# A change to a kernel

A Trainium2 kernel in Tile. Each change is traced through the code before it is run; then its result is given, and at the end why.

## The inputs

From the reference program:

~~~python
D_MODEL = 1024
BATCH = 1
SEQ = 256
DEPTH = 1
PLE_DIM = 256
N_DIFF_HEADS = 8
DIFF_HEAD_DIM = 64
DIFF_V_DIM = 2 * DIFF_HEAD_DIM
N_RET_HEADS = 4
RET_KEY_DIM = 128
RET_VAL_DIM = 2 * RET_KEY_DIM
D_FF = 4 * D_MODEL
Q_BLOCK = 128
RET_CHUNK = 128
EPS = 1e-6
DIFF_QK_W = N_DIFF_HEADS * 2 * DIFF_HEAD_DIM
DIFF_V_W = N_DIFF_HEADS * DIFF_V_DIM
RET_QK_W = N_RET_HEADS * RET_KEY_DIM
RET_V_W = N_RET_HEADS * RET_VAL_DIM
IN_SPLITS = (DIFF_QK_W, DIFF_QK_W, DIFF_V_W,
             RET_QK_W, RET_QK_W, RET_V_W, RET_V_W,
             D_MODEL, D_MODEL)
D_IN = sum(IN_SPLITS)
D_MIX = D_MODEL
MLA_HEADS = 8
MLA_NOPE = 64
MLA_ROPE = 32
MLA_V = 64
MLA_Q_RANK = 384
MLA_KV_RANK = 256
ROPE_BASE = 10000.0
MOBA_HEADS = 8
MOBA_HEAD_DIM = 64
MOBA_BLOCK = 256
MOBA_TOPK = 3
D_FF_2 = 2816
FFN_RES = 0.5
NEG_INF = -1e30
IN_SPLITS_2 = (MLA_Q_RANK, MLA_KV_RANK, MLA_ROPE,
             MOBA_HEADS * MOBA_HEAD_DIM, MOBA_HEADS * MOBA_HEAD_DIM, MOBA_HEADS * MOBA_HEAD_DIM)
def setup_inputs(seed=0):
    out = dict(first_inputs(seed))
    for name, value in second_inputs(seed + 1).items():
        if name != "x":
            out[name + "_2"] = value
    return out
def setup_inputs(seed=0):
    import zlib
    import numpy as np
    out = dict(_drawn_inputs(seed))
    spreads = {}
    factors = {'g_mix': 2.747,
     'lam_k1': 4.012,
     'lam_q2': 4.191,
     'g_diff_sub': 6.138,
     'g_ret_sub': 8.0,
     'g_mlp': 3.106,
     'g_ple': 200.0,
     'ffn1_norm_2': 6.52,
     'mix_norm_2': 6.453,
     'mla_q_norm_2': 8.0,
     'mla_kv_norm_2': 8.0,
     'ffn2_norm_2': 7.572,
     'final_norm_2': 20.45}
    for name, (base, spread) in spreads.items():
        noise = np.random.default_rng([zlib.crc32(name.encode()), seed]).standard_normal(out[name].shape)
        drawn = base * np.exp(spread * noise) if base else spread * noise
        out[name] = __import__('jax').numpy.asarray(drawn.astype(out[name].dtype))
    for name, factor in factors.items():
        out[name] = (out[name] * factor).astype(out[name].dtype)
    return out
~~~

## The kernel

This version passes the check below. Parts that the changes do not touch are left out, as marked.

~~~python
import math
from collections import deque
from contextlib import ExitStack
import numpy as np
import concourse.bacc as bacc
import concourse.bass as bass
import concourse.tile as tile
from concourse import mybir
from concourse.bass_utils import run_bass_kernel_spmd
F32 = mybir.dt.float32
F32R = mybir.dt.float32r
I32 = mybir.dt.int32
AF = mybir.ActivationFunctionType
OP = mybir.AluOpType
AX = mybir.AxisListType
S = 256
D = 1024
EPS = 1e-6
BIG = 1e32
LAM_INIT = 0.8 - 0.6 * math.exp(0.0)
SLOPES = [2.0 ** -(h + 1) for h in range(8)]
MLA_SCALE = 96.0 ** -0.5
RET_SCALE = 128.0 ** -0.5
N_RAW = 3
N_HL = 5
N_R = 12
L_PLE = 2
L_MIX = 3
L_FFN = 3
Y1 = 2
Y2 = 2
Y3 = 1
N_WARM = 6
N_L = 4
N_P = 2
N_F = 10
class Pair:
    def __init__(self, hi, lo):
        self.hi, self.lo = hi, lo
class Banks:
    def __init__(self, ps, name):
        self.tiles = [ps.tile([128, 512], F32, name=f"{name}_{b}") for b in range(2)]
    def __getitem__(self, key):
        return self.tiles[key[1]][(key[0],) + key[2:]]
class Net:
    def __init__(self, nc, tc, ctx, I, out):
        self.nc, self.tc, self.I, self.out = nc, tc, I, out
        self.sb = ctx.enter_context(tc.tile_pool(name="sb", bufs=1))
        self.tmp = ctx.enter_context(tc.tile_pool(name="tmp", bufs=2))
        self.ps = ctx.enter_context(tc.tile_pool(name="ps", bufs=1, space=bass.MemoryType.PSUM))
        ctx.enter_context(tc.manual_schedule())
        self.raw = [self.sb.tile([128, 2048], F32, name=f"raw{i}") for i in range(N_RAW)]
        self.wh = [self.sb.tile([128, 1024], F32R, name=f"wh{i}") for i in range(N_HL)]
        self.wl = [self.sb.tile([128, 1024], F32R, name=f"wl{i}") for i in range(N_HL)]
        self.rfree = deque(self.sb.tile([128, 1024], F32R, name=f"r{i}") for i in range(N_R))
        self.ffree = deque(self.sb.tile([128, 1024], F32, name=f"f{i}") for i in range(N_F))
        self.G = [Banks(self.ps, f"g{i}") for i in range(2)]
        self.B01 = Banks(self.ps, "b01")
        self.B2 = self.ps.tile([128, 512], F32, name="b2")
        self.B3 = self.ps.tile([128, 512], F32, name="b3")
        self.ng = 0
        self.nsmall = 0
        self.pieces = []
        self.units = []
        self.queue = deque()
        self.active = []
        self.wait = 0
        self.held = set()
        self.Lfree = deque(self.sb.tile([128, 2, 384], F32, name=f"L{i}") for i in range(N_L))
        self.pfree = deque(self.sb.tile([128, 2, 384], F32, name=f"pT{i}") for i in range(N_P))
    def R(self):
        self.minr = min(getattr(self, "minr", 99), len(self.rfree) - 1)
        return self.rfree.popleft()
    def Fs(self):
        self.minf = min(getattr(self, "minf", 99), len(self.ffree) - 1)
        return self.ffree.popleft()
    def freeR(self, *ts):
        self.rfree.extend(ts)
    def freeF(self, *ts):
        self.ffree.extend(ts)
    def small(self, n, dt=F32):
        self.nsmall += 1
        return self.sb.tile([128, n], dt, name=f"sm{self.nsmall}")
    def few(self, n, dt=F32):
        return self.tmp.tile([128, 8], dt, name="few", tag="few", bufs=96)[:, :n]
    def pair(self, n):
        hs = [self.R() for _ in range((n + 3) // 4)]
        ls = [self.R() for _ in range((n + 3) // 4)]
        p = Pair([hs[t // 4][:, t % 4 * 256:t % 4 * 256 + 256] for t in range(n)],
                 [ls[t // 4][:, t % 4 * 256:t % 4 * 256 + 256] for t in range(n)])
        p.slots = hs + ls
        p.hs, p.ls = hs, ls
        return p
    def mm(self, out, a, b, start, stop):
        self.nc.tensor.matmul(out, a, b, start=start, stop=stop, skip_group_check=True)
    def mm3(self, out, ah, al, bh, bl, start, stop):
        self.mm(out, ah, bh, start, False)
        self.mm(out, ah, bl, False, False)
        self.mm(out, al, bh, False, stop)
    def tr(self, out, a, n=128):
        self.nc.tensor.transpose(out, a, self.ident[:n, :n])
    def act(self, out, a, f=AF.Copy, **k):
        self.nc.scalar.activation(out, a, f, **k)
    def tt(self, out, a, b, op):
        self.nc.vector.tensor_tensor(out, a, b, op=op)
    def ts(self, out, a, s1, s2, op0, op1=None):
        if op1 is None:
            self.nc.vector.tensor_scalar(out, a, s1, None, op0=op0)
        else:
            self.nc.vector.tensor_scalar(out, a, s1, s2, op0=op0, op1=op1)
    def stt(self, out, a, s, b, op0, op1):
        self.nc.vector.scalar_tensor_tensor(out, a, s, b, op0=op0, op1=op1)
    def sub_hi(self, lo, z, hi):
        self.tt(lo, z, hi.bitcast(F32), OP.subtract)
# ... lines 115 to 138 left out
    def piece(self, parts, units):
        p = len(self.pieces)
        self.pieces.append(parts)
        for i, (off, size, u) in enumerate(units):
            u["piece"], u["off"], u["size"] = p, off, size
            u["last"] = i == len(units) - 1
            self.units.append(u)
    def dma_piece(self, p, part=None):
        if p >= len(self.pieces):
            return
        raw = self.raw[p % N_RAW]
        for src, off, a, pitch, c0, n in self.pieces[p]:
            dst = raw[:, off:off + a * pitch].rearrange("p (a b) -> p a b", b=pitch)[:, :, c0:c0 + n]
            k = slice(0, a) if part is None else slice(part * (a // 2), (part + 1) * (a // 2))
            self.nc.sync.dma_start(dst[:, k, :], src[:, k, :])
    def wsrc(self, j):
        u = self.units[j]
        n = u["size"]
        return (self.raw[u["piece"] % N_RAW][:, u["off"]:u["off"] + n],
                self.wh[j % N_HL][:, :n], self.wl[j % N_HL][:, :n])
    def split_hi(self, upto):
        while self.nhi <= min(upto, len(self.units) - 1):
            src, hi, _ = self.wsrc(self.nhi)
            self.act(hi, src)
            self.nhi += 1
    def split_lo(self, upto):
        while self.nlo <= min(upto, len(self.units) - 1):
            src, hi, lo = self.wsrc(self.nlo)
            self.sub_hi(lo, src, hi)
            u = self.units[self.nlo]
            if u["last"]:
                self.dma_piece(u["piece"] + N_RAW)
            self.nlo += 1
    @staticmethod
    def wap(w, r0, nk, c0, n):
        return w[r0:r0 + 128 * nk, c0:c0 + n].rearrange("(k p) n -> p k n", p=128)
    def unit(self, pe, pre=None, post=None):
        return {"pe": pe, "pre": pre, "post": post}
    def run_units(self):
        held = deque()
        for i, u in enumerate(self.units):
            self.at = i
# ... lines 181 to 189 left out
            if u["post"]:
                held.append(u["post"])
            while held and (self.xstat or not getattr(held[0], "scaled", False)):
                held.popleft()()
    def launch(self, gen, gap=1, when=None):
        self.queue.append((gen, gap, when, self.at + 2))
    def step(self):
        for g in list(self.active):
            try:
                next(g)
            except StopIteration:
                self.active.remove(g)
        self.wait -= 1
        while self.queue and self.wait <= 0:
# ... lines 204 to 208 left out
            next(gen)
            self.active.append(gen)
    def now(self, gen):
        self.active.append(gen)
    def want(self, *banks):
        while self.held & set(banks):
            yield
    def get(self, free):
        while not free:
            yield
        return free.popleft()
    def drain(self, cond):
        n = 0
        while not cond():
            self.at += 1
            self.step()
            n += 1
            assert n < 200, "tasks do not end"
        self.drained = getattr(self, "drained", 0) + n
    def ws_pe(self, outs, act, kts, first, last, n=512):
        def pe(hi, lo):
            js, ts = range(len(kts)), range(n // 128)
            for j, t in ([(j, t) for t in ts for j in js] if last else [(j, t) for j in js for t in ts]):
                c = slice(j * n + t * 128, j * n + t * 128 + 128)
                a, kt = act(), kts[j]
                self.mm3(outs()[t], hi[:, c], lo[:, c], a.hi[kt], a.lo[kt],
                         first and j == 0 and t % 2 == 0, last and j == len(kts) - 1)
        return pe
    def as_pe(self, outs, act, kts, n, first, last, blocks=(0, 1)):
        def pe(hi, lo):
            a = act()
            for j, kt in enumerate(kts):
                for b in blocks:
                    t = slice(b * 128, b * 128 + 128)
                    c = slice(j * n, j * n + n)
                    o = outs()[b]
                    self.mm(o, a.hi[kt][:, t], hi[:, c], first and j == 0, False)
                    self.mm(o, a.hi[kt][:, t], lo[:, c], False, False)
                    self.mm(o, a.lo[kt][:, t], hi[:, c], False, last and j == len(kts) - 1)
        return pe
    def gemm(self, w, act, c0, kind, post, kts=range(8), r0=0, pre=None, n=512, scaled=False, per=None, halves=False):
        kts = list(kts)
        st = {}
        def begin():
            if pre:
                pre()
            st["g"] = self.G[self.ng % 2]
            self.ng += 1
        def outs():
            g = st["g"]
            if kind == "ws":
                return [g[:, t // 2, t % 2 * 256:t % 2 * 256 + 256] for t in range(4)]
            return [g[:, b, :n] for b in range(2)]
        def end():
            post(st["g"])
        end.scaled = scaled
        if halves:
            for h in range(2):
                def outs2(h=h):
                    return [st["g"][:, h, t * 256:t * 256 + 256] for t in range(2)]
                def end2(h=h):
                    post(st["g"], h)
                end2.scaled = scaled
                us = []
                for i in range(2):
                    f = self.ws_pe(outs2, act, kts[4 * i:4 * i + 4], i == 0, i == 1, 256)
                    us.append((1024 * i, 1024, self.unit(f, begin if h == i == 0 else None, end2 if i else None)))
                self.piece([(self.wap(w, r0 + 128 * kts[0], 8, c0 + 256 * h, 256), 0, 8, 256, 0, 256)], us)
            return
        per = per or (2 if n > 256 else 4)
        units = []
        for i in range(0, len(kts), per):
            ks = kts[i:i + per]
            first, last = i == 0, i + per >= len(kts)
            f = (self.ws_pe(outs, act, ks, first, last) if kind == "ws"
                 else self.as_pe(outs, act, ks, n, first, last))
            units.append((ks, self.unit(f, begin if first else None, end if last else None)))
        for i in range(0, len(units), 2):
            two = units[i:i + 2]
            ks = [k for u in two for k in u[0]]
            us, off = [], 0
            for kk, u in two:
                us.append((off, len(kk) * n, u))
                off += len(kk) * n
            self.piece([(self.wap(w, r0 + 128 * ks[0], len(ks), c0, n), 0, len(ks), n, 0, n)], us)
    def prologue(self):
        nc, sb, I = self.nc, self.sb, self.I
        x = I["x"]
        xt = [self.Fs(), self.Fs()]
        def load_x(h):
            for b in range(2):
                c = slice(h * 512, h * 512 + 512)
                nc.sync.dma_start(xt[b][:, c], x[0, b * 128:b * 128 + 128, c])
# ... lines 302 to 305 left out
        rows0 = sb.tile([8, 128], F32, name="rows0")
        rows = sb.tile([62, 128], F32, name="rows")
        def load_gain(name, n, dst):
            nc.sync.dma_start(dst, bass.AP(tensor=I[name].tensor, offset=I[name].offset, ap=[[128, n], [1, 128]]))
# ... lines 310 to 325 left out
        self.ones = sb.tile([128, 128], F32, name="ones")
        nc.gpsimd.memset(self.ones, 1.0)
        self.ident = sb.tile([128, 128], F32, name="ident")
# ... lines 329 to 331 left out
        self.g = sb.tile([128, 70], F32, name="gains")
        self.rb = sb.tile([128, 256], F32, name="rb")
        self.rb1 = sb.tile([128, 256], F32, name="rb1")
        self.diag = sb.tile([128, 2, 128], F32, name="diag")
        self.acc = [sb.tile([128, 256], F32, name=f"acc{i}") for i in range(2)]
# ... lines 337 to 340 left out
        gm = self.gc("g_mix")
        banks = [self.B01[:, 0], self.B01[:, 1], self.B2, self.B3] + [self.G[1][:, i % 2, i // 2 * 256:] for i in range(4)]
        def warm(n):
            for _ in range(n):
                self.mm(self.G[0][:, 0, 0:128], self.ones, self.ones, True, True)
        def transposes(ts):
            for t in ts:
                for b in range(2):
                    self.tr(banks[t][:, b * 128:b * 128 + 128], xt[b][:, t * 128:t * 128 + 128])
        warm(4)
        transposes(range(2))
        nc.tensor.transpose(self.B3[:, 504:512], rows0, self.ident[:8, :8])
        self.act(self.g[:, 0:8], self.B3[:, 504:512])
        transposes(range(2, 4))
        transposes(range(4, 8))
        warm(N_WARM)
        self.nhi = self.nlo = 0
        for t in range(8):
# ... lines 359 to 393 left out
    def gc(self, name):
        r0 = self.gcol[name][0]
        return lambda t: self.g[:, r0 + t:r0 + t + 1]
    def rest_of_prologue(self):
        nc, sb, I = self.nc, self.sb, self.I
        s1, s2 = self.Fs(), self.Fs()
        self.dm = sb.tile([128, 384], F32, name="dm")
# ... lines 401 to 409 left out
        self.pt = sb.tile([128, 2, 256], F32, name="p_tok")
# ... lines 411 to 436 left out
        self.decay = sb.tile([128, 4, 384], F32, name="decay")
# ... lines 438 to 441 left out
    def positions(self):
        nc, sb = self.nc, self.sb
# ... lines 444 to 446 left out
        P = self.I["positions_2"]
# ... lines 448 to 451 left out
        yield
        nc.vector.tensor_copy(pq, posc)
        nc.vector.tensor_copy(pk, posr)
        self.dm2, self.mask = self.decay[:, 0, :], self.decay[:, 1, :]
        for c, k, b in ((slice(0, 128), slice(0, 128), 0), (slice(128, 384), slice(0, 256), 1)):
# ... lines 457 to 477 left out
        self.CC = sb.tile([128, 2, 32], F32, name="rope_cos")
        self.SS = sb.tile([128, 2, 32], F32, name="rope_sin")
# ... lines 480 to 487 left out
    def causal(self, t, fill):
        for c in (slice(0, 128), slice(256, 384)):
            self.nc.gpsimd.affine_select(t[:, c], t[:, c], pattern=[[-1, 128]], compare_op=OP.is_ge, fill=fill,
                                         base=0, channel_multiplier=1)
    def make_diag(self, r=None):
        r = self.r if r is None else r
        for b in range(2):
            self.ts(self.diag[:, b, :], self.ident, r[:, b:b + 1], None, OP.mult)
    def bcast(self, rb):
        self.mm(self.B3[:, 256:512], self.ones, self.diag.rearrange("p a b -> p (a b)"), True, True)
        self.act(rb, self.B3[:, 256:512])
    def mean_sq(self, a, o):
        for b in range(2):
            self.mm(o[:, b:b + 1], a[:, b * 128:b * 128 + 128], self.mean_col, True, True)
# ... lines 502 to 520 left out
    def add_up(self, a, cs):
        for i, c in enumerate(cs[1:]):
            self.nc.gpsimd.tensor_tensor(a, a if i else cs[0], c, op=OP.add)
    def chain(self, ts, weighted=False, late=2):
# ... lines 525 to 527 left out
        for _ in range(late):
            yield
        yield from self.want("B3")
        o, ms = self.B3[:, 0:4], self.few(4)
        for i in range(2 if weighted else 1):
            self.mean_sq(self.acc[i], o[:, 2 * i:2 * i + 2])
# ... lines 534 to 541 left out
        yield
        yield from self.want("B3")
        self.bcast(self.rb)
        self.xstat = True
        if weighted:
            self.make_diag(self.r1)
            yield
            yield
            yield from self.want("B3")
            self.bcast(self.rb1)
            gf = self.gc("g_final")
# ... lines 553 to 558 left out
    def xtile(self, t):
        return self.xT[t // 4][:, t % 4 * 256:t % 4 * 256 + 256]
# ... lines 561 to 574 left out
    def group_tiles(c, h=None):
        return range(4 * c, 4 * c + 4) if h is None else range(4 * c + 2 * h, 4 * c + 2 * h + 2)
    def drop_x(self):
        if self.xn.slots:
            self.freeR(*self.xn.slots)
            self.xn.slots = []
    def lo_x(self, t, g):
        self.stt(self.nx.lo[t], self.xtile(t), g(t), self.nx.hi[t].bitcast(F32), OP.mult, OP.subtract)
    def rb2(self, rb=None):
        rb = self.rb if rb is None else rb
        return rb[:, None, :].to_broadcast([128, 2, 256])
    @staticmethod
    def v2(ap):
        return ap.rearrange("p (a b) -> p a b", b=256)
    def split2(self, zs, hi, lo):
        for _ in self.split2_later(zs, hi, lo):
            pass
    def split2_later(self, zs, hi, lo):
        cs = [slice(0, 512), slice(512, 1024)]
        for z, c in zip(zs, cs):
            self.act(hi[:, c], z)
        yield
        for z, c in zip(zs, cs):
            self.sub_hi(lo[:, c], z, hi[:, c])
    def ev_rows(self, g, scale=None):
        f = self.Fs()
        for b in range(2):
            z = self.v2(f[:, b * 512:b * 512 + 512])
            if scale is None:
                self.tt(z, self.v2(g[:, b]), self.rb2(), OP.mult)
            else:
                self.stt(z, self.v2(g[:, b]), scale, self.rb2(), OP.mult, OP.mult)
        return f
    def ev_tok(self, g, f=AF.Copy):
        s = self.Fs()
        for b in range(2):
            self.act(s[:, b * 512:b * 512 + 512], g[:, b], f, scale=self.r[:, b:b + 1])
        return s
    def block1_mix(self):
        w = self.I["w_in"][0]
        X = lambda: self.xn
        self.qa, self.ka, self.va = {}, {}, {}
        def qk(dst, key, c0, scale=None):
            def post(g):
                dst[key] = self.ev_rows(g, scale)
            self.gemm(w, X, c0, "ws", post, scaled=True)
        def vv(dst, key, c0, after=None):
            def post(g):
                dst[key] = self.ev_tok(g)
                if after:
                    after()
            self.gemm(w, X, c0, "as", post, scaled=True)
# ... lines 627 to 637 left out
        def heads(i):
            def go():
                self.dY[i] = self.Fs()
                if i == 0:
                    self.ya, self.yr = self.pair(8), self.pair(8)
                for l in range(4):
                    self.launch(self.diff_head(i, l), 3)
                self.launch(self.diff_norm(i), 1, lambda: self.dn[i] == 4)
            return go
# ... lines 647 to 652 left out
        def rets():
            for c in range(2):
                self.rY[c] = self.Fs()
            for h in range(4):
                self.launch(self.ret_head(h), 2)
            self.launch(self.ret_norm(), 1, lambda: self.rn == 4 and len(self.rg) == 2)
        vv(self.ret, "v1", 4608, rets)
        def gr(c):
            def post(g):
                self.rg[c] = self.ev_tok(g, AF.Silu)
            self.gemm(w, X, 5120 + 512 * c, "as", post)
# ... lines 664 to 668 left out
        def gate(key, c0, drop=False):
            def sigmoid(f):
                self.act(f, f, AF.Sigmoid)
                yield
            def post(g):
                self.gate[key] = self.ev_rows(g)
                self.now(sigmoid(self.gate[key]))
                if drop:
                    self.drop_x()
            self.gemm(w, X, c0, "ws", post)
# ... lines 679 to 683 left out
        def post_r(c):
            def post(g):
                f = self.gate["r", c]
                for b in range(2):
                    s = slice(b * 512, b * 512 + 512)
                    self.tt(f[:, s], f[:, s], g[:, b], OP.mult)
            return post
        def post_a(c):
            def post(g):
                f, a = self.gate["r", c], self.gate["a", c]
                hi, lo = self.mix.hs[c], self.mix.ls[c]
                for b in range(2):
                    s = slice(b * 512, b * 512 + 512)
                    self.tt(a[:, s], a[:, s], g[:, b], OP.mult)
                    self.tt(a[:, s], a[:, s], f[:, s], OP.add)
                self.split2([a[:, 0:512], a[:, 512:1024]], hi, lo)
                self.freeF(f, a)
                if c == 1:
                    self.freeR(*self.ya.slots, *self.yr.slots)
            return post
        def need(cond):
            return lambda: self.drain(cond)
        for c in range(2):
            self.gemm(self.I["w_branch_ret"][0], yr, 512 * c, "ws", post_r(c), pre=need(lambda: self.rfin))
        def need_a():
            self.drain(lambda: self.dfin[0] and self.dfin[1])
            if not hasattr(self, "mix"):
                self.mix = self.pair(8)
        for c in range(2):
            self.gemm(self.I["w_branch_diff"][0], ya, 512 * c, "ws", post_a(c), pre=need_a)
        def post_o(c):
            def post(g, h=None):
                def add(t):
                    i = t % 4
                    self.tt(self.xtile(t), self.xtile(t), g[:, i // 2, i % 2 * 256:i % 2 * 256 + 256], OP.add)
                ts = self.group_tiles(c, h)
                self.new_x(ts, add, self.gc("g_mlp"))
                if ts[-1] == 7:
                    self.freeR(*self.mix.slots)
                self.now(self.chain(ts))
            return post
        for c in range(2):
            self.gemm(self.I["w_out"][0], lambda: self.mix, 512 * c, "ws", post_o(c), halves=c == 1)
    def scores(self, q, k):
        for e in range(2):
            self.mm(self.B01[:, e, 0:128], q[e][:, 0:128], k[e][:, 0:128], True, True)
        for e in range(2):
            self.mm(self.B01[:, e, 128:384], q[e][:, 128:256], k[e], True, True)
    def softmax(self, logits, L):
        logits(L)
        nm, s, rs = self.few(4), self.few(4), self.few(4)
        for b, c in ((0, slice(0, 128)), (1, slice(128, 384))):
            self.nc.vector.tensor_reduce(nm[:, 2 * b:2 * b + 2], L[:, :, c], axis=AX.X, op=OP.max, negate=True)
        yield
        for b, c in ((0, slice(0, 128)), (1, slice(128, 384))):
            for e in range(2):
                i = 2 * b + e
                self.act(L[:, e, c], L[:, e, c], AF.Exp, bias=nm[:, i:i + 1], accum_out=s[:, i:i + 1])
        yield
        self.nc.vector.reciprocal(rs, s)
        return rs
    def probsT(self, ps, src, dst):
        for i in range(3):
            self.tr(ps[:, i * 128:i * 128 + 128], src[:, i * 128:i * 128 + 128])
        self.act(dst, ps[:, 0:384])
    def values(self, o, n, pT, v):
        for qb, ks in ((0, (0,)), (1, (0, 1))):
            for kb in ks:
                t = slice(qb * 128, qb * 128 + 128) if kb == 0 else slice(256, 384)
                self.mm(o[:, qb * n:qb * n + n], pT[:, t], v(kb), kb == 0, kb == qb)
    def diff_head(self, i, l):
# ... lines 755 to 757 left out
        L = yield from self.get(self.Lfree)
        yield from self.want("B01")
        self.scores([self.qa[i][r, c] for r in rows], [self.ka[i][r, c] for r in rows])
        def logits(L):
            for e in range(2):
                self.stt(L[:, e], self.dm, -SLOPES[h], self.B01[:, e, 0:384], OP.mult, OP.add)
        rs = yield from self.softmax(logits, L)
        rl = self.few(2)
        self.ts(rl, rs[:, 1::2], self.lam[:, 0:1], None, OP.mult)
        for b, cc in ((0, slice(0, 128)), (1, slice(128, 384))):
            self.ts(L[:, 1, cc], L[:, 1, cc], rl[:, b:b + 1], None, OP.mult)
            self.stt(L[:, 0, cc], L[:, 0, cc], rs[:, 2 * b:2 * b + 1], L[:, 1, cc], OP.mult, OP.subtract)
        yield
        yield
        pT = yield from self.get(self.pfree)
        yield from self.want("B2")
        self.probsT(self.B2, L[:, 0], pT[:, 0])
        self.Lfree.append(L)
        yield
        yield from self.want("B3")
        o = self.B3[:, 0:256]
        self.values(o, 128, pT[:, 0], lambda kb: self.va[i][:, kb * 512 + l * 128:kb * 512 + l * 128 + 128])
        self.pfree.append(pT)
        Y = self.dY[i][:, c]
        self.act(Y, o)
        junk = self.tmp.tile([128, 256], F32, name="jk", tag="jk", bufs=2)
        for b in range(2):
            bs = slice(b * 128, b * 128 + 128)
            self.act(junk[:, bs], Y[:, bs], AF.Square, accum_out=self.dss[i][:, 2 * l + b:2 * l + b + 1])
        self.dn[i] += 1
    def split_rows(self, o, g, hi, lo):
        for a, gc, h in zip(o, g, hi):
            self.act(h, a, scale=gc)
        yield
        for a, gc, h, l in zip(o, g, hi, lo):
            self.stt(l, a, gc, h.bitcast(F32), OP.mult, OP.subtract)
    def diff_norm(self, i):
        self.freeF(self.qa[i], self.ka[i], self.va[i])
        ms = self.few(8)
        self.ts(ms, self.dss[i], 1.0 / 128, EPS, OP.mult, OP.add)
        r = self.rsqrt(ms, 8, self.dss[i])
        yield
        Y = self.dY[i]
        for l in range(4):
            for b in range(2):
                s = Y[:, l * 256 + b * 128:l * 256 + b * 128 + 128]
                self.ts(s, s, r[:, 2 * l + b:2 * l + b + 1], None, OP.mult)
        yield
        yield
        for p in range(2):
            yield from self.want("B2")
            self.held.add("B2")
            for l in (2 * p, 2 * p + 1):
                for b in range(2):
                    self.tr(self.B2[:, l % 2 * 256 + b * 128:l % 2 * 256 + b * 128 + 128],
                            Y[:, l * 256 + b * 128:l * 256 + b * 128 + 128])
            t = 4 * i + 2 * p
            yield from self.split_rows([self.B2[:, 0:256], self.B2[:, 256:512]], [self.gd[:, 0:1]] * 2,
                                       self.ya.hi[t:t + 2], self.ya.lo[t:t + 2])
            self.held.remove("B2")
            yield
        self.freeF(Y)
        self.dfin[i] = True
    def ret_head(self, h):
        c = slice(h * 256, h * 256 + 256)
        q, k = self.ret["q"][:, c], self.ret["k"][:, c]
        p = self.B2
        pT = yield from self.get(self.pfree)
        yield from self.want("B2")
        self.mm(p[:, 0:256], k[:, 0:128], q, True, True)
        self.mm(p[:, 256:384], k[:, 128:256], q[:, 128:256], True, True)
        self.stt(pT[:, 0], p[:, 0:384], RET_SCALE, self.decay[:, h, :], OP.mult, OP.mult)
        yield
        yield
        yield from self.want("B3")
        o = self.B3
        v = self.ret[f"v{h // 2}"]
        self.values(o, 256, pT[:, 0], lambda kb: v[:, kb * 512 + h % 2 * 256:kb * 512 + h % 2 * 256 + 256])
        self.pfree.append(pT)
        Y = self.rY[h // 2][:, h % 2 * 512:h % 2 * 512 + 512]
        self.act(Y, o)
        junk = self.tmp.tile([128, 256], F32, name="jk", tag="jk", bufs=2)
        for b in range(2):
            self.act(junk, Y[:, b * 256:b * 256 + 256], AF.Square, accum_out=self.rss[:, 2 * h + b:2 * h + b + 1])
        self.rn += 1
    def ret_norm(self):
        self.freeF(*self.ret.values())
        ms = self.few(8)
        self.ts(ms, self.rss, 1.0 / 256, EPS, OP.mult, OP.add)
        r = self.rsqrt(ms, 8, self.rss)
        yield
        def scale(h):
            for b in range(2):
                s = self.rY[h // 2][:, h % 2 * 512 + b * 256:h % 2 * 512 + b * 256 + 256]
                g = self.rg[h // 2][:, b * 512 + h % 2 * 256:b * 512 + h % 2 * 256 + 256]
                self.stt(s, s, r[:, 2 * h + b:2 * h + b + 1], g, OP.mult, OP.mult)
        scale(0)
        yield
        gr = self.gc("g_ret_sub")
        for h in range(4):
            if h < 3:
                scale(h + 1)
            yield from self.want("B3")
            self.held.add("B3")
            Y = self.rY[h // 2][:, h % 2 * 512:h % 2 * 512 + 512]
            o = [self.B3[:, j * 256:j * 256 + 256] for j in range(2)]
            for j in range(2):
                for b in range(2):
                    self.tr(o[j][:, b * 128:b * 128 + 128], Y[:, b * 256 + j * 128:b * 256 + j * 128 + 128])
            yield from self.split_rows(o, [gr(2 * h), gr(2 * h + 1)], self.yr.hi[2 * h:2 * h + 2],
                                       self.yr.lo[2 * h:2 * h + 2])
            self.held.remove("B3")
            yield
        self.freeF(*self.rY.values(), *self.rg.values())
        self.rfin = True
    def down_tiles(self):
        return [self.B01[:, t // 2, t % 2 * 256:t % 2 * 256 + 256] for t in range(4)] + \
               [(self.B2, self.B3)[t // 2][:, t % 2 * 256:t % 2 * 256 + 256] for t in range(4)]
    def down(self, w, i, r0, act, nk, first, last, post):
        for c in range(2):
            us = []
            if last and c == 1 and nk == 4:
                for h in range(2):
                    f = self.ws_pe(lambda h=h: self.down_tiles()[4 + 2 * h:6 + 2 * h], act, range(4), first, last, 256)
                    us.append((h * 1024, 1024, self.unit(f, None, lambda h=h: post(1, h))))
                self.piece([(self.wap(w, r0, nk, 512 + 256 * h, 256), 1024 * h, nk, 256, 0, 256) for h in range(2)], us)
                continue
            for j in range(0, nk, 2):
                f = self.ws_pe(lambda c=c: self.down_tiles()[4 * c:4 * c + 4], act, [j, j + 1],
                               first and j == 0, last and j + 2 == nk)
                p = (lambda c=c: post(c)) if j + 2 == nk else None
                us.append((j * 512, 1024, self.unit(f, None, p)))
            self.piece([(self.wap(w, r0, nk, 512 * c, 512), 0, nk, 512, 0, 512)], us)
    def split_free(self, f, hh):
        yield from self.split2_later([f[:, 0:512], f[:, 512:1024]], hh.hs[0], hh.ls[0])
        self.freeF(f)
# ... lines 894 to 896 left out
        def up(i):
            def post(g):
                hh = self.h[i] = self.pair(4)
                f = self.ev_rows(g)
                zs = [f[:, 0:512], f[:, 512:1024]]
                for z in zs:
                    self.stt(z, z, 0.0, z, OP.max, OP.mult)
                self.now(self.split_free(f, hh))
            self.gemm(w1, lambda: self.xn, 512 * i, "ws", post, scaled=True)
        def dn(i):
            def post(c, h=None):
                if c == 1 and h != 0:
                    self.freeR(*self.h[i].slots)
                if i == 7:
                    tiles = self.down_tiles()
                    ts = self.group_tiles(c, h)
                    self.new_x(ts, lambda t: self.tt(self.xtile(t), self.xtile(t), tiles[t], OP.add), self.gc("g_ple"))
                    self.now(self.chain(ts))
            self.down(w2, i, 512 * i, lambda: self.h[i], 4, i == 0, i == 7, post)
# ... lines 916 to 923 left out
    def also(f, g):
        def both():
            if f:
                f()
            g()
        return both
    def side_of_ffn(self):
        self.now(self.p_split())
        self.now(self.positions())
    def p_split(self):
        slot = self.R()
        self.pp = Pair([slot[:, 0:256], slot[:, 256:512]], [slot[:, 512:768], slot[:, 768:1024]])
        self.pp_slot = slot
        g = self.G[self.ng % 2]
        self.ng += 1
        for j in range(2):
            for b in range(2):
                self.tr(g[:, 0, j * 256 + b * 128:j * 256 + b * 128 + 128], self.pt[:, b, j * 128:j * 128 + 128])
        self.act(slot[:, 0:512], g[:, 0])
        yield
        self.sub_hi(slot[:, 512:1024], g[:, 0], slot[:, 0:512])
    def ple(self):
        self.pw = {}
        def post_p(c):
            def post(g):
                f = self.pw[c] = self.Fs()
                for b in range(2):
                    self.act(f[:, b * 512:b * 512 + 512], g[:, b])
                if c == 1:
                    self.freeR(self.pp_slot)
            return post
# ... lines 955 to 966 left out
                def add(t):
                    if t % 2 == 0:
                        b = t % 4 // 2
                        self.tt(sg[b], sg[b], f[:, b * 512:b * 512 + 512], OP.mult)
                        x = self.xT[c][:, b * 512:b * 512 + 512]
                        self.tt(x, x, sg[b], OP.add)
# ... lines 973 to 981 left out
    def swiglu(self, pre, g_next, final=False):
# ... lines 983 to 985 left out
        def silu(f, n=1024):
            self.act(f[:, 0:n], f[:, 0:n], AF.Silu)
            yield
            for c in range(0, n, 512):
                self.tt(self.v2(f[:, c:c + 512]), self.v2(f[:, c:c + 512]), self.rb2(), OP.mult)
        def gate(i):
            def post(g):
                f = sg[i] = self.ev_rows(g)
                self.now(silu(f))
            self.gemm(wg, lambda: self.xn, 512 * i, "ws", post, scaled=True)
        def up(i):
            def post(g):
                hh = self.h[i] = self.pair(4)
                f = sg[i]
                for b in range(2):
                    s = slice(b * 512, b * 512 + 512)
                    self.tt(f[:, s], f[:, s], g[:, b], OP.mult)
                self.now(self.split_free(f, hh))
            self.gemm(wu, lambda: self.xn, 512 * i, "ws", post)
        def both():
            st = {}
            def begin():
                st["g"] = self.G[self.ng % 2]
                self.ng += 1
            def outs():
                return [st["g"][:, t // 2, t % 2 * 256:t % 2 * 256 + 256] for t in range(4)]
            def post():
                self.now(later(st["g"]))
            def later(g):
                hh = self.h[5] = self.pair(2)
                f = self.Fs()
                self.tt(self.v2(f[:, 0:512]), self.v2(g[:, 0]), self.rb2(), OP.mult)
                yield
                yield from silu(f, 512)
                self.tt(f[:, 0:512], f[:, 0:512], g[:, 1], OP.mult)
                yield
                self.act(hh.hs[0][:, 0:512], f[:, 0:512])
                yield
                self.sub_hi(hh.ls[0][:, 0:512], f[:, 0:512], hh.hs[0][:, 0:512])
                self.freeF(f)
            for i in range(2):
                us = []
                for j in range(2):
                    k = 4 * i + 2 * j
                    f = self.ws_pe(outs, lambda: self.xn, [k, k + 1], k == 0, k == 6)
                    us.append((j * 1024, 1024, self.unit(f, begin if k == 0 else None, post if k == 6 else None)))
                self.piece([(self.wap(wg, 512 * i, 4, 2560, 256), 0, 4, 512, 0, 256),
                            (self.wap(wu, 512 * i, 4, 2560, 256), 0, 4, 512, 256, 256)], us)
# ... lines 1034 to 1037 left out
            def post(c):
                if c == 1:
                    self.freeR(*self.h[i].slots)
                if i == 5:
                    assert self.x1_done
                    tiles = self.down_tiles()
                    for ts in [range(4)] if c == 0 else [range(4, 6), range(6, 8)]:
                        self.new_x(ts, lambda t: self.stt(self.xtile(t), tiles[t], 0.5, self.xtile(t), OP.mult, OP.add),
                                   self.gc(g_next))
                        self.now(self.chain(ts, late=L_MIX))
# ... lines 1048 to 1057 left out
    def down_final(self, wd, i, nk):
        def outs(c):
            return lambda: [self.B01[:, c, :], (self.B2, self.B3)[c]]
        if i < 5:
            for c in range(2):
                us = []
                for j in range(0, nk, 2):
# ... lines 1065 to 1068 left out
                    p = (lambda: self.freeR(*self.h[i].slots)) if i < 4 and c == 1 and j + 2 == nk else None
                    us.append((j * 512, 1024, self.unit(f, None, p)))
                self.piece([(self.wap(wd, 512 * i, nk, 512 * c, 512), 0, nk, 512, 0, 512)], us)
            return
        self.put_off = [[], []]
        def fin():
            self.fss = self.small(4)
            for c in range(2):
                self.finish(0, c)
            for c in range(2):
                for f, hi, lo in self.put_off[c]:
                    f(hi, lo)
                self.finish(1, c)
# ... lines 1082 to 1084 left out
    def first_block(self, outs, i, kts, c):
        def pe(hi, lo):
            self.as_pe(outs, lambda: self.h[i], kts, 512, False, i == 5, (0,))(hi, lo)
            self.put_off[c].append((self.as_pe(outs, lambda: self.h[i], kts, 512, False, i == 5, (1,)), hi, lo))
        return pe
    def finish(self, b, c):
        f, ss = self.xtok[b], self.fss[:, 2 * b + c:2 * b + c + 1]
        cs = [slice(0, 512), slice(512, 1024)]
        s = cs[c]
        o = self.B01[:, c, :] if b == 0 else (self.B2, self.B3)[c]
        self.stt(f[:, s], o, 0.5, f[:, s], OP.mult, OP.add)
        self.act(self.xsq[:, s], f[:, s], AF.Square, accum_out=ss)
# ... lines 1097 to 1108 left out
        def put_out():
            self.stt(f[:, s], f[:, s], r, self.grow[:, s], OP.mult, OP.mult)
            self.nc.sync.dma_start(self.out[0, rows, s], f[:, s])
# ... lines 1112 to 1114 left out
    def x_tokens(self):
# ... lines 1116 to 1124 left out
        for c in range(2):
            for b in range(2):
                p = (self.B01[:, 0], self.B01[:, 1], self.B2, self.B01[:, 0])[n]
                n += 1
                yield from self.want("B01", "B2")
                for i in range(4):
                    self.tr(p[:, i * 128:i * 128 + 128], self.xtile(4 * c + i)[:, b * 128:b * 128 + 128])
# ... lines 1132 to 1134 left out
    def block2_mix(self):
        w = self.I["w_in_2"][0]
        X = lambda: self.xn
# ... lines 1138 to 1142 left out
        def post_c(c):
            def post(g):
                for b in range(2):
                    if c == 0:
                        self.cF[b] = self.Fs()
                    self.act(self.cF[b][:, c * 336:c * 336 + 336], g[:, b, 0:336])
                if c == 1:
                    self.now(self.latents())
            return post
# ... lines 1152 to 1154 left out
        def uq(i):
            def post(g):
                f = self.mla["qF", i] = self.Fs()
                for b in range(2):
                    self.act(f[:, b * 384:b * 384 + 384], g[:, b, 0:384], scale=self.rq[:, b:b + 1])
                self.now(self.rope(f))
            self.gemm(wq, lambda: self.cq, 384 * i, "as", post, kts=range(3), n=384,
                      pre=lambda: self.drain(lambda: self.latent))
        def ukv(i):
            def post(g):
# ... lines 1165 to 1167 left out
                for b in range(2):
# ... lines 1169 to 1173 left out
                    self.act(v, kv[:, :, 64:128], scale=self.rkv[:, b:b + 1])
                    self.nc.vector.tensor_copy(fk[:, :, 64:96], self.kr[:, b, None, :].to_broadcast([128, 4, 32]))
                if i == 1:
                    self.freeR(*self.cT)
# ... lines 1178 to 1180 left out
        def moba():
            for j in range(4):
                self.launch(self.attn_pair(j, "moba"))
        def post_m(key, scale):
            def post(g):
                self.m[key] = self.ev_rows(g, scale)
                if key == "k":
                    moba()
            return post
        def post_mv(g):
            self.drop_x()
            self.m["v"] = self.ev_tok(g)
# ... lines 1193 to 1203 left out
            def begin():
                if k == 0:
                    for c in range(2):
                        st[c] = self.G[self.ng % 2]
                        self.ng += 1
                self.drain(lambda: (("mla", "moba")[k // 4], k % 4) in self.adone)
            def pe(hi, lo):
                o = self.oT[k // 4]
                for t in range(8):
                    c, p = slice(t * 128, t * 128 + 128), st[t // 4][:, t % 4 // 2, t % 2 * 256:t % 2 * 256 + 256]
                    self.mm3(p, hi[:, c], lo[:, c], o.hi[k % 4], o.lo[k % 4], k == 0 and t % 2 == 0, k == 7)
            def post():
                for c in range(2):
                    self.post_o2(c, st[c])
# ... lines 1218 to 1221 left out
    def post_o2(self, c, g):
        def add(t):
            i = t % 4
            self.tt(self.xtile(t), self.xtile(t), g[:, i // 2, i % 2 * 256:i % 2 * 256 + 256], OP.add)
        for ts in [range(4)] if c == 0 else [range(4, 6), range(6, 8)]:
            self.new_x(ts, add, self.gc("ffn2_norm_2"))
            self.now(self.chain(ts, late=L_FFN))
        if c == 1:
            self.freeR(*self.oT[0].slots, *self.oT[1].slots)
            self.now(self.x_tokens())
    def latents(self):
        ss, ms = self.few(4), self.few(4)
        junk = self.Fs()
        for b in range(2):
            self.act(junk[:, 0:384], self.cF[b][:, 0:384], AF.Square, scale=self.r[:, b:b + 1], accum_out=ss[:, b:b + 1])
            self.act(junk[:, 384:640], self.cF[b][:, 384:640], AF.Square, scale=self.r[:, b:b + 1],
                     accum_out=ss[:, 2 + b:3 + b])
        yield
# ... lines 1240 to 1244 left out
        def tiles(ts, o, bank):
            yield from self.want(bank)
            self.held.add(bank)
            for t, p in zip(ts, o):
                for b in range(2):
                    self.tr(p[:, b * 128:b * 128 + 128], self.cF[b][:, t * 128:t * 128 + 128])
            yield from self.split_rows(o, [gs[t] for t in ts], [his[t] for t in ts], [los[t] for t in ts])
            self.held.remove(bank)
        yield from tiles((0, 1), [self.B2[:, 0:256], self.B2[:, 256:512]], "B2")
        self.ts(ms[:, 0:2], ss[:, 0:2], 1.0 / 384, EPS, OP.mult, OP.add)
        self.ts(ms[:, 2:4], ss[:, 2:4], 1.0 / 256, EPS, OP.mult, OP.add)
# ... lines 1256 to 1259 left out
        self.cq, self.ckv = Pair(his[:3], los[:3]), Pair(his[3:], los[3:])
        yield from tiles((2, 3), [self.B3[:, 0:256], self.B3[:, 256:512]], "B3")
        yield from tiles((4,), [self.B01[:, 0, 0:256]], "B01")
        self.latent = True
        yield
        kr = self.kr = self.sb.tile([128, 2, 32], F32, name="kr")
        t1, t2 = (junk[:, i:i + 64].rearrange("p (b c) -> p b c", c=32) for i in (0, 64))
        for b in range(2):
            self.ts(t1[:, b], self.cF[b][:, 640:672], self.r[:, b:b + 1], None, OP.mult)
# ... lines 1269 to 1271 left out
        self.tt(kr, t1, t2, OP.add)
        self.freeF(junk, *self.cF.values())
    def rope(self, f):
        t = self.tmp.tile([128, 4, 32], F32, name="rt", tag="rt")
        for b in range(2):
            v = f[:, b * 384:b * 384 + 384].rearrange("p (h c) -> p h c", c=96)
            x, x1, x2 = v[:, :, 64:96], v[:, :, 64:80], v[:, :, 80:96]
            C = self.CC[:, b, None, :].to_broadcast([128, 4, 32])
# ... lines 1280 to 1286 left out
    def attn_pair(self, j, kind):
        if kind == "mla":
            qf, kf = self.mla["qF", j // 2], self.mla["kF", j // 2]
            T = self.Fs()
            yield from self.want("B2", "B3")
            for e in range(2):
                p = (self.B2, self.B3)[e]
                for i, f in enumerate((qf, kf)):
                    for b in range(2):
# ... lines 1296 to 1303 left out
            def logits(L):
                for e in range(2):
                    self.stt(L[:, e], self.B01[:, e, 0:384], MLA_SCALE, self.mask, OP.mult, OP.add)
        else:
            c = slice(j * 256, j * 256 + 256)
# ... lines 1309 to 1311 left out
            def logits(L):
                for e in range(2):
                    self.stt(L[:, e], self.dm2, -SLOPES[2 * j + e], self.B01[:, e, 0:384], OP.mult, OP.add)
        L = yield from self.get(self.Lfree)
        yield from self.want("B01")
        self.scores(q, k)
        if kind == "mla":
            self.freeF(T)
        rs = yield from self.softmax(logits, L)
        for _ in range(Y1):
            yield
        pT = yield from self.get(self.pfree)
        while v is None:
            v = self.m.get("v")
            if v is None:
                yield
        yield from self.want("B2", "B3")
        for e in range(2):
            self.probsT((self.B2, self.B3)[e], L[:, e], pT[:, e])
        self.Lfree.append(L)
        for _ in range(Y2):
            yield
        if key not in self.oT:
            self.oT[key] = self.pair(4)
        o = self.oT[key]
        yield from self.want("B2")
        p = self.B2[:, 0:256].rearrange("p (b e d) -> p b e d", e=2, d=64)
        for b, ks in ((0, (0,)), (1, (0, 1))):
            for e in range(2):
                for kb in ks:
                    t = slice(b * 128, b * 128 + 128) if kb == 0 else slice(256, 384)
                    self.mm(p[:, b, e], pT[:, e, t], v[:, kb * 512 + j * 128 + e * 64:kb * 512 + j * 128 + e * 64 + 64],
                            b == e == kb == 0, kb == b)
        self.pfree.append(pT)
        y = self.tmp.tile([128, 256], F32, name="jk", tag="jk", bufs=2)
        self.tt(y.rearrange("p (n d) -> p n d", d=64), self.B2[:, 0:256].rearrange("p (n d) -> p n d", d=64),
                rs[:, :, None].to_broadcast([128, 4, 64]), OP.mult)
        for _ in range(Y3):
            yield
        yield from self.want("B3")
        self.held.add("B3")
        z = self.B3[:, 0:256]
        for b in range(2):
            self.tr(z[:, b * 128:b * 128 + 128], y[:, b * 128:b * 128 + 128])
        self.act(o.hi[j], z)
        yield
        self.sub_hi(o.lo[j], z, o.hi[j])
        self.held.remove("B3")
        self.adone.add((kind, j))
        if kind == "mla":
            self.mla["n"] += 1
            if self.mla["n"] == 4:
                self.freeF(self.mla["v"])
        else:
            self.nmo += 1
            if self.nmo == 4:
                self.freeF(*self.m.values())
    def build(self):
        self.oT = {}
        self.block1_mix()
        self.relu_ffn()
        self.ple()
        self.swiglu("ffn1", "mix_norm_2")
        self.block2_mix()
        self.swiglu("ffn2", None, final=True)
        self.prologue()
        self.run_units()
NAMES = [
    "x", "p", "g_mix", "w_in", "lam_q1", "lam_k1", "lam_q2", "lam_k2", "g_diff_sub", "g_ret_sub", "w_branch_diff",
    "w_branch_ret", "w_out", "g_mlp", "w_ff1", "w_ff2", "g_ple", "w_ple_gate", "w_ple", "g_final", "positions_2",
    "ffn1_norm_2", "ffn1_w_gate_2", "ffn1_w_up_2", "ffn1_w_down_2", "mix_norm_2", "w_in_2", "mla_q_norm_2",
    "mla_w_uq_2", "mla_kv_norm_2", "mla_w_ukv_2", "w_out_2", "ffn2_norm_2", "ffn2_w_gate_2", "ffn2_w_up_2",
    "ffn2_w_down_2", "final_norm_2"]
def build(nc, tc, I, out):
    with ExitStack() as ctx:
        Net(nc, tc, ctx, I, out).build()
def kernel(**inputs):
    nc = bacc.Bacc("TRN2", target_bir_lowering=False, num_devices=1)
    arrays, aps = {}, {}
    for name in NAMES:
        a = np.ascontiguousarray(inputs[name])
        arrays[f"in_{name}"] = a
        aps[name] = nc.dram_tensor(f"in_{name}", a.shape, mybir.dt.from_np(a.dtype), kind="ExternalInput").ap()
    out = nc.dram_tensor("out", (1, S, D), F32, kind="ExternalOutput").ap()
    with tile.TileContext(nc) as tc:
        build(nc, tc, aps, out)
    r = run_bass_kernel_spmd(nc, [arrays], core_ids=[0])
    return r.results[0]["out"]
~~~

## The check

Each version is built for the chip and then run in the instruction-level simulator with its race detector on. The run must end, and the outputs must be finite and agree with the reference within bounds. A version can fail by a data race, a semaphore race, a deadlock, NaN or inf, wrong values, a read of memory that it has not written, or a refusal by the build. The simulator fills memory that was never written with NaN and refuses most reads of bytes that still belong to an earlier tile. Tile gives a tile its slot at its first write; tiles of one tag take their slots in the order in which the code first writes them, while other ready work may be reordered; a deadlock over slots is found when the kernel is built.

## Change 1, to the kernel above

~~~diff
--- before.py
+++ after.py
@@ -29,7 +29,7 @@
 L_FFN = 3
 Y1 = 2
 Y2 = 2
-Y3 = 1
+Y3 = 2
 N_WARM = 6
 N_L = 4
 N_P = 2
~~~

### Trace

1. The diff has one hunk: `Y3 = 1` becomes `Y3 = 2`. It is used only in `attn_pair`, in `for _ in range(Y3): yield`, between the DVE write of `y` and the PE transposes that read it. Touched: tag `jk` (`bufs=2`, [128, 256] F32), banks B2 and B3, the `held` set, and indirectly the pT slots (`N_P = 2`) and `o.hi`/`o.lo`. No shape or operand changes.

2. Are the operands still legal? `self.tr(z[:, ...], y[:, ...])` still reads SBUF into PSUM, and `self.act(o.hi[j], z)` and `sub_hi` still read PSUM. The instructions are identical and only their emission positions move. SBUF use does not grow. This closes.

3. Can B2 or pT be overwritten early? `self.pfree.append(pT)` and the `self.tt(y..., self.B2[:, 0:256], ...)` both come before the moved yields, so nothing in the delay still needs B2 or pT. `rs` is last read in that same `tt`. The `few` ring of 96 is therefore unaffected. Closed.

4. Can B3 be taken during the extra yield? It is not held there; the code asks `yield from self.want("B3")` after the delay and then runs `self.held.add("B3")`. z is produced and consumed under that hold. Closed.

5. The `jk` ring: how many `y` tiles can be live in emission order? Generators run in `active` order, once per step. Name the points P (probsT), V (values, `y` written, two steps after P) and T (transposes, Y3 steps after V at the earliest). B3 is held from T to the next step, so T happens for at most one pair per step, and P needs `want("B2", "B3")`, so no later pair passes P in a step where an earlier one does T.

6. First trips, pairs ready one per step, Y3 = 2. P0 at step 0, P1 at 1, P2 at 2 (pT freed by V0), P3 at 3 (pT freed by V1). V0 to V3 fall at 2, 3, 4, 5. T0 is at 4 and comes before V2 in that step; T1 is at 5 and comes before V3. Two `y` live at most, so four evenly spaced pairs fit.

7. A longer run: pair 4 takes a pT at step 4 but B3 is held by T0; pair 5 takes one at step 5 but T1 holds it. T2 at 6 and T3 at 7 keep both blocked. At step 8 pair 3 releases B3 and pairs 4 and 5 both pass P. V4 and V5 are then both at step 10, and pairs 6 and 7 take the two freed pT and both pass P at 10.

8. Step 12: T4 transposes `y4` and holds B3. Pair 5 is refused B3. V6 writes `y6` into the slot of `y4`, which is fine. V7 writes `y7`, which needs the slot of `y5`, but the reader of `y5` is emitted only at step 13.

9. Does that resolve by itself? The transpose of `y5` writes B3 and must follow pair 4's `self.sub_hi(o.lo[j], z, o.hi[j])`, which reads B3 on DVE and is emitted at step 13, after the `y7` write. The Trainium skill's PSUM page says the VectorE queue is strict FIFO. So `y7` waits for the transpose of `y5`, that waits for pair 4's `sub_hi`, and that sits behind `y7`. This is a cycle over slots.

10. Same run with Y3 = 1: P0, P1, P2 at 0, 1, 2; pairs 3 and 4 both pass P at 6 and V at 8; pairs 5 and 6 pass P at 8. T3 is at 9 and T4 at 10, where T4 precedes V5 and V6. The extra yield is what loses this margin.

11. Does the bunching occur? There are four "mla" and four "moba" pairs, `launch` defaults to gap 1, and `while v is None` keeps a pT while waiting, which also bunches two P's. The gemm order of `block2_mix`, the mla launch lines and parts of `step` and `run_units` are left out, so the alignment cannot be fixed. If the two groups run apart and evenly, step 6 holds and the version passes.

12. Weighing: values, races and unwritten reads stay guarded by Tile's dependencies and by `held`. The one fault found is the `jk` ring of two, which closes into a cycle whenever two doubled P steps follow each other. With eight pairs competing for two pT and one B3, that is the likelier course. The forecast is a deadlock found at the build, with moderate confidence.

Verdict before the run: it deadlocks (chance of passing: 40 in 100).

### Result

The version deadlocked.

~~~text
DeadlockException: Deadlock detected!
Tile jk_7946 (needed by I-7947, InstTensorTensor from kernel.py::105) is waiting for a slot of tag 'jk' (without tag= or offset=, a tile's tag is its name) of pool 'tmp' (bufs=2); all of that tag's slots are held by jk_7884, jk_7938.
If the tiles on a line above must be live at the same time, raise bufs= for their tag or give some of them another tag.
  line 1396, in kernel: with tile.TileContext(nc) as tc:
~~~

## Trying a fix

Steps 8 and 9 found this: `jk_7946`, written by I-7947, needs a third slot while `jk_7884` and `jk_7938` hold both, the doubled V over an untransposed `y`. `Y3 = 2` set it off. Tag `jk` must supply three slots, declared alike at its three places.

~~~diff
--- before.py
+++ after.py
@@ -781,5 +781,5 @@
         Y = self.dY[i][:, c]
         self.act(Y, o)
-        junk = self.tmp.tile([128, 256], F32, name="jk", tag="jk", bufs=2)
+        junk = self.tmp.tile([128, 256], F32, name="jk", tag="jk", bufs=3)
         for b in range(2):
             bs = slice(b * 128, b * 128 + 128)
@@ -837,5 +837,5 @@
         Y = self.rY[h // 2][:, h % 2 * 512:h % 2 * 512 + 512]
         self.act(Y, o)
-        junk = self.tmp.tile([128, 256], F32, name="jk", tag="jk", bufs=2)
+        junk = self.tmp.tile([128, 256], F32, name="jk", tag="jk", bufs=3)
         for b in range(2):
             self.act(junk, Y[:, b * 256:b * 256 + 256], AF.Square, accum_out=self.rss[:, 2 * h + b:2 * h + b + 1])
@@ -1344,5 +1344,5 @@
                             b == e == kb == 0, kb == b)
         self.pfree.append(pT)
-        y = self.tmp.tile([128, 256], F32, name="jk", tag="jk", bufs=2)
+        y = self.tmp.tile([128, 256], F32, name="jk", tag="jk", bufs=3)
         self.tt(y.rearrange("p (n d) -> p n d", d=64), self.B2[:, 0:256].rearrange("p (n d) -> p n d", d=64),
                 rs[:, :, None].to_broadcast([128, 4, 64]), OP.mult)
~~~

With two pT, two doubled V steps leave at most three `y` tiles once the oldest is transposed; the B3 hold then keeps further pairs from P. Three slots therefore break the wait. The third costs 256 × 4 = 1024 bytes per partition, and left-out allocations hide the SBUF total. That space risk, or a fourth live `y` from an unseen launch order, is smaller than the evidence for three. Chance of passing: 83 in 100.

The patched version passed the check.

The run confirms that three slots let the build finish and that the left-out allocations leave room; the patched version was not run on a chip. The patch cures the fault and keeps `Y3 = 2`. It gives up 1024 bytes per partition. The two `junk` edits were not tested alone, and a separate tag for `y` would, by steps 7 and 8, need three slots of its own, since `y5`, `y6` and `y7` are all tiles of `y`. The bound of three rests partly on left-out launch lines.

## Why change 1 failed

The deciding rule is that, where a further tile of a tag is first written, the tag's slots must cover that tile together with the tiles written but not yet read, if that write stands ahead, in its engine's queue, of work that the pending reads need. It follows from Tile's slots and the order of emission in step 9, which `tc.manual_schedule()` keeps on each engine. Nothing in `attn_pair` counts outstanding `y`; likely only the earlier transposes under `Y3 = 1` kept two enough.

On a chip. The build stops while the instructions are being ordered, so no program exists and nothing reaches a chip.

The trace in hindsight. The forecast of a deadlock at the build was right, and steps 8 and 9 decided it. The recount of steps 6, 7 and 8 gives the same step numbers, and so does step 10 for `Y3 = 1`. Steps 7, 8 and 11 rested on left-out launch and gemm lines, and "the likelier course" in step 12 was a guess; the failing run settles the doubt of step 11. The patched version passes with one more slot and `Y3 = 2` kept, which agrees with the fault named in step 12. The "whenever" of step 12 is too wide: had pairs 6 and 7 passed P at step 11 instead of 10, V6 and V7 would fall at step 13, after the transpose of `y5` in that step, and two slots would do.

To carry over. When a delay between a tile's write and its last read is lengthened in interleaved generators, step them by hand and count the tiles written but not yet read in emission order against the tag's `bufs`, including steps where two generators are released together.
